# A change to a kernel

A Trainium2 kernel in raw Bass. Each change is traced through the code before it is run; then its result is given, and at the end why.

## The inputs

From the reference program:

~~~python
D_MODEL = 1024
BATCH = 1
SEQ = 512
DEPTH = 2
DEC_BATCH = 8
DEC_SEQ = 1
PAST_LEN = 512
PAGE_SIZE = 128
N_A_LAYERS = DEPTH // 2
N_B_LAYERS = DEPTH - N_A_LAYERS
SSM_EXPAND = 2
SSM_WIDTH = SSM_EXPAND * D_MODEL
SSM_GROUP = 16
SSM_GROUPS = SSM_WIDTH // SSM_GROUP
SSM_STATE = 64
SSM_CHUNK = 128
DT_MIN = 0.001
DT_MAX = 0.1
HEAD_DIM = 64
N_HEADS = D_MODEL // HEAD_DIM
ATTN_WIDTH = N_HEADS * HEAD_DIM
DILATION_GROUPS = ((128, 1), (512, 4), (2048, 16))
N_GROUPS = len(DILATION_GROUPS)
MAX_WINDOW = max(w for w, _ in DILATION_GROUPS)
ALIBI_MAX_EXP = 8.0
RMS_EPS = 1e-6
NEG_INF = -1e30
kernel_name = 'yoco_s5_dilated_alibi_step'
~~~

The reference program's inputs, by name, type and shape:

~~~text
x_prompt: float32 [1, 512, 1024]
x_sample: float32 [8, 1, 1024]
state_s5_re: float32 [1, 8, 128, 64]
state_s5_im: float32 [1, 8, 128, 64]
cache_kv: float32 [8, 512, 2, 16, 64]
a_norm_pre: float32 [1, 1024]
a_w_in: float32 [1, 1024, 4096]
a_lam_re: float32 [1, 128, 64]
a_lam_im: float32 [1, 128, 64]
a_log_dt: float32 [1, 128]
a_b_re: float32 [1, 128, 64, 16]
a_b_im: float32 [1, 128, 64, 16]
a_c_re: float32 [1, 128, 16, 64]
a_c_im: float32 [1, 128, 16, 64]
a_d: float32 [1, 2048]
a_w_glu: float32 [1, 2048, 4096]
a_b_glu: float32 [1, 4096]
a_w_out: float32 [1, 2048, 1024]
a_norm_post: float32 [1, 1024]
kv_norm: float32 [1024]
w_kv: float32 [1024, 2048]
b_norm_pre: float32 [1, 1024]
b_w_in: float32 [1, 1024, 4096]
b_w_out: float32 [1, 1024, 1024]
b_norm_post: float32 [1, 1024]
~~~

## The kernel

This version passes the check below. Parts that the changes do not touch are left out, as marked.

~~~python
import math
from contextlib import ExitStack
import concourse.bass as bass
from concourse import mybir
F32 = mybir.dt.float32
F32R = mybir.dt.float32r
ALU = mybir.AluOpType
ACT = mybir.ActivationFunctionType
AX_X = mybir.AxisListType.X
P = 128
D = 1024
DT = D // P
W2 = 2048
WT = W2 // P
SEQ = 512
NS = 8
TOK = SEQ + NS
CUTS = ((0, 256), (256, TOK))
G = 128
NP = G // 2
CH = 16
ST = 64
L = 8
NC = SEQ // L
EPS = 1e-6
C_FIRST = NC + 1
C_LAST = C_FIRST + NS
# ... lines 28 to 31 left out
N_HEADS = 16
HD = 64
# ... lines 34 to 39 left out
    def at(self, name, shape, offset, dtype=F32):
        size = 4
        for n in shape[1:]:
            size *= n
        size = (size + 31) // 32 * 32
        assert self.base + offset + size <= self.end, (name, offset, size, self.end - self.base)
        return self.nc.alloc_sbuf_tensor_at(name, shape, dtype, offset=self.base + offset), offset + size
class Dense:
    def __init__(self, ctx, nc, mem, name, units):
        def sem(x):
            return nc.alloc_semaphore(f"{name}_{x}")
        self.nc = nc
        self.mem = mem
        self.units = units
# ... lines 54 to 61 left out
    def split_hi(self, act, n, s, turn):
        act.wait_ge(self.landed[s], 16 * (turn + 1))
        act.wait_ge(self.unit_read, n + 1)
        act.activation(self.mem.wh[s][:, :, :], self.mem.raw[s][:, :, :], ACT.Copy).then_inc(self.hi_ready, 1)
    def split_lo(self, pool, n, s):
        pool.wait_ge(self.hi_ready, n + 1)
        pool.tensor_tensor(self.mem.wl[s][:, :, :], self.mem.raw[s][:, :, :],
                           self.mem.wh[s][:, :, :].bitcast(F32), ALU.subtract).then_inc(self.lo_ready, 1)
    def start(self, pe):
        pe.sem_inc(self.unit_read, 2)
        for a in range(2):
            pe.sem_inc(self.acc_free[a], 1)
    def start_raw(self, pool):
        pool.sem_inc(self.lo_ready, 2)
    def wait_tile(self, eng, t):
        eng.wait_ge(self.unit_read, (t + 1) * self.units + 2)
    def multiply(self, pe, n, s, a, xh, xl, k0, first, last):
        nc, mem = self.nc, self.mem
# ... lines 80 to 88 left out
    def tile(self, pe, t, a, turn, xh, xl):
        pe.wait_ge(self.acc_free[a], turn + 1)
# ... lines 91 to 97 left out
def cols(i, n=P):
    return bass.ds(i * n, n)
# ... lines 100 to 113 left out
    mem = Memory(nc)
    o = 0
    mem.ident, o = mem.at("ident", [P, P], o)
    mem.ones, o = mem.at("ones", [P, P], o)
    mem.vec, o = mem.at("vec", [P, NVEC], o)
    mem.cst, o = mem.at("cst", [P, 8], o)
    o = 2048
    mem.xT, o = mem.at("xT", [P, DT, TOK], o)
    mem.acth_at = o
    mem.acth, o = mem.at("act_hi", [P, WT, TOK], o, F32R)
    mem.actl_at = o
    mem.actl, o = mem.at("act_lo", [P, WT, TOK], o, F32R)
    mem.ring_at = o
    mem.raw, mem.wh, mem.wl = [], [], []
# ... lines 128 to 135 left out
    mem.rest = o
    return mem
def setup(nc, mem, ten, dram):
    R = mem.rest
    mem.XH, o = mem.at("XH", [P, C_LAST, 2, NP], R)
    mem.Ct, o = mem.at("Ct", [P, 2, NP, CH], o)
    mem.apow, o = mem.at("apow", [P, L + 1, 2, NP], o)
    mem.p3_at = o
    mem.Bt, o = mem.at("Bt", [P, 2, NP, CH], o)
    mem.cb, o = mem.at("cb", [P, L, 2, NP], o)
    mem.Xs, o = mem.at("Xs", [P, NS, 2, NP], o)
    mem.Ksb, o = mem.at("Ksb", [P, G, CH], o)
    mem.p1_at = o
# ... lines 149 to 162 left out
    with ExitStack() as ctx:
        def sem(x):
            return nc.alloc_semaphore(f"setup_{x}")
        x_in, v_in, c_in, h_in, l_in, b_in = (sem(x) for x in ("x_in", "vec_in", "c_in", "h0_in", "lam_in", "b_in"))
        masks = sem("masks")
        full, free = sem("transposed"), sem("moved")
# ... lines 169 to 209 left out
        def _(pe):
            pe.wait_ge(masks, 3)
            pe.wait_ge(x_in, 16 * 9)
            for f in range(DT):
# ... lines 214 to 217 left out
                nc.tensor.transpose(acc[f % 2][:, SEQ:SEQ + NS], xsam[:, P * f:P * f + P],
                                    mem.ident[0:NS, 0:NS]).then_inc(full, 1)
# ... lines 220 to 240 left out
        def _(act):
            act.wait_ge(l_in, 48)
            act.activation(dtr[:, :], ldt[:, :], ACT.Exp).then_inc(a_out, 1)
            act.wait_ge(a_in, 1)
            act.activation(w[:, 0, :], ls[:, 0, :], ACT.Exp).then_inc(a_out, 1)
# ... lines 246 to 248 left out
        def _(v):
            count = [0]
            def link(ins):
                count[0] += 1
                ins.then_inc(dve, 1)
                v.wait_ge(dve, count[0])
# ... lines 255 to 266 left out
            v.sem_inc(free, 1)
            v.sem_inc(a_in, 1)
            for ri in range(2):
                v.wait_ge(full, 10 + ri)
                v.tensor_copy(mem.Ct[:, ri, :, :], acc[1 - ri][:, :].rearrange("p (c o) -> p c o", o=CH)).then_inc(free, 1)
# ... lines 272 to 287 left out
            v.sem_inc(a_in, 1)
# ... lines 289 to 326 left out
class Norm:
    def __init__(self, ctx, nc, mem, name, at):
        def sem(x):
            return nc.alloc_semaphore(f"{name}_{x}")
        self.nc, self.mem, self.name = nc, mem, name
# ... lines 332 to 339 left out
        self.root, at = mem.at(f"{name}_root", [P, TOK], at)
        self.rstd, at = mem.at(f"{name}_rstd", [P, TOK], at)
# ... lines 342 to 349 left out
    def add(self, pe, f):
# ... lines 351 to 365 left out
    def apply(self, v, gains, first, n0=0):
        mem = self.mem
        def low(f):
            v.wait_ge(self.act_hi, n0 + f + 1)
            v.tensor_tensor(mem.actl[:, first + f, :], self.tmp[f % 2][:, :],
                            mem.acth[:, first + f, :].bitcast(F32), ALU.subtract).then_inc(self.act_lo, 1)
# ... lines 372 to 384 left out
NB = 8
BG = G // NB
BP = BG // 2
def states(nc, mem, ten, dram):
    U = []
# ... lines 390 to 408 left out
    with ExitStack() as ctx:
        def sem(x):
            return nc.alloc_semaphore(f"states_{x}")
# ... lines 412 to 422 left out
        def _(sp):
# ... lines 424 to 426 left out
            def store_and_gather(b, s):
                for i in range(2):
                    sp.wait_ge(u_copied, 2 * b + i + 1)
                    sp.dma_start(su[cols(2 * b + i), :], ust[i][:, :]).then_inc(u_stored, 16)
                sp.wait_ge(u_stored, 32 * b + 64)
                sp.wait_ge(x_full, 4 * b + 4)
                for j in range(L):
                    sp.dma_start(U[s][CH * j:CH * j + CH, :, 0:NC], su_p[j, :, cols(b, BG), :]).then_inc(U_in[s], 16)
                sp.dma_start(U[s][0:CH, :, C_FIRST:C_LAST], su_s[:, cols(b, BG), :]).then_inc(U_in[s], 16)
                sp.dma_start(U[s][P - CH:P, :, C_LAST:UC], su_s[:, cols(b, BG), :]).then_inc(U_in[s], 16)
            sp.sem_inc(u_stored, 32)
# ... lines 438 to 452 left out
        def _(act):
# ... lines 454 to 459 left out
            def copy_u(m, i, b):
# ... lines 461 to 464 left out
                act.sem_inc(dn.acc_free[i], 1)
# ... lines 466 to 481 left out
        def _(v):
            v.sem_inc(mul_done, 1)
# ... lines 484 to 488 left out
            def build(b):
# ... lines 490 to 493 left out
                for z in range(2):
# ... lines 495 to 498 left out
                    v.tensor_tensor(tab[:, :, z, :], t1[:, :, :, :].rearrange("p c j i -> p c (j i)"),
                                    t2[:, :, :, :].rearrange("p c j i -> p c (j i)"),
                                    ALU.subtract if z == 0 else ALU.add).then_inc(mul_done, 1)
# ... lines 502 to 507 left out
            def copy_k(b):
                v.wait_ge(k_full, b + 1)
                v.tensor_copy(mem.Ksb[:, cols(b, BG), :], aux[2][:, 0:BG * CH].rearrange("p (g o) -> p g o", o=CH)).then_inc(k_free, 1)
# ... lines 511 to 528 left out
        def _(pe):
            dn.start(pe)
            pe.sem_inc(x_full, 8)
            pe.sem_inc(x_free, 2)
            pe.sem_inc(tr_free, 2)
# ... lines 534 to 551 left out
            def inputs(b, s, turn):
                pe.wait_ge(U_in[s], 160 * turn + 160)
# ... lines 554 to 575 left out
def gate_and_scan(nc, mem, ten, dram):
# ... lines 577 to 592 left out
    with ExitStack() as ctx:
        def sem(x):
            return nc.alloc_semaphore(f"scan_{x}")
# ... lines 596 to 602 left out
        def _(sp):
            for s in range(2):
                sp.sem_inc(z_stored[s], 16)
            for n in range(2):
                dn.load(sp, n, n, w[:, :, W2 + P * n:W2 + P * n + P])
            for j in range(L):
                sp.dma_start(kk[:, :, 14 - j, :], mem.Ksb[CH * j:CH * j + CH, :, :]).then_inc(k_stored, 16)
            sp.wait_ge(zeroed, 1)
            for t in range(7):
                sp.dma_start(kk[:, :, t, :], zer[0:CH, :, :, :].rearrange("p z c o -> p (z c) o")).then_inc(k_stored, 16)
            def store(m, i):
                sp.wait_ge(z_copied, m + 1)
                sp.dma_start(dram["z"][cols(m), :], zst[i][:, :]).then_inc(z_stored[i], 16)
# ... lines 616 to 622 left out
            for z, (pn, sn) in enumerate((("p_re", "s_re"), ("p_im", "s_im"))):
                sp.dma_start(ten[pn][0, 0, :, :].rearrange("(c e) p -> c (e p)", e=2), srow[:, z, 0, :]).then_inc(s_out, 16)
                sp.dma_start(ten[sn][0, :, :, :].rearrange("s (c e) p -> c s (e p)", e=2), srow[:, z, 1:NS + 1, :]).then_inc(s_out, 16)
# ... lines 626 to 630 left out
        def _(pool):
            dn.start_raw(pool)
            pool.memset(zer[0:CH, :, :, :], 0.0).then_inc(zeroed, 1)
            paired(pool, 0, WT, lambda n, q, h: dn.split_lo(pool, n, q))
        @block.scalar
        def _(act):
            for n in range(2):
                dn.split_hi(act, n, n, 0)
            def silu(m, i, h):
# ... lines 640 to 643 left out
                act.sem_inc(dn.acc_free[i], 1)
# ... lines 645 to 651 left out
        def _(v):
            a8 = mem.apow[:, L, 0, :].unsqueeze(1).broadcast_to([P, 2, NP])
            v.tensor_scalar(a8i[:, 0, :], mem.apow[:, L, 1, :], -1.0, None, ALU.mult)
            v.tensor_copy(a8i[:, 1, :], mem.apow[:, L, 1, :]).then_inc(step, 1)
            v.wait_ge(step, 1)
            with v.Fori(0, NC // 4) as h:
                for q in range(4):
# ... lines 659 to 665 left out
                    v.tensor_tensor(m1[:, :, :], m1[:, :, :], m2[:, :, :], ALU.add).then_inc(step, 1)
                    v.wait_ge(step, 3 * c + 3)
                    v.tensor_tensor(now, now, m1[:, :, :], ALU.add).then_inc(step, 1)
                    v.wait_ge(step, 3 * c + 4)
            count = [0]
            def link(ins):
                count[0] += 1
                ins.then_inc(fin, 1)
                v.wait_ge(fin, count[0])
# ... lines 675 to 684 left out
            v.sem_inc(ended, 1)
# ... lines 686 to 703 left out
def outputs(nc, mem, ten, dram):
    o = mem.p3_at
    T, U, C8, Y = [], [], [], []
    for s in range(2):
        t, o = mem.at(f"toeplitz{s}", [P, BG, P], o)
        T.append(t)
        t, o = mem.at(f"Uy{s}", [P, BG, UC], o)
# ... lines 711 to 713 left out
        t, o = mem.at(f"Y{s}", [P, BG, YC], o)
        Y.append(t)
    o = mem.ring_at
    hb, o = mem.at("h_dense", [P, 2, BP, YC], o)
    t1, o = mem.at("c_t1", [P, BP, L, CH], o)
    t2, o = mem.at("c_t2", [P, BP, L, CH], o)
# ... lines 720 to 729 left out
    su_p = su[:, 0:SEQ].rearrange("(g i) (j c) -> j i g c", i=CH, j=L)
    su_s = su[:, SEQ:TOK].rearrange("(g i) s -> i g s", i=CH)
    sy_p = sy[:, 0:SEQ].rearrange("(g i) (j c) -> j i g c", i=CH, j=L)
    sy_s = sy[:, SEQ:TOK].rearrange("(g i) s -> i g s", i=CH)
    with ExitStack() as ctx:
        def sem(x):
            return nc.alloc_semaphore(f"outputs_{x}")
# ... lines 737 to 750 stand in the diff
                for j in range(L):
# ... lines 752 to 763 stand in the diff
                    sp.dma_start(yt[i][:, :], sy[cols(m), :]).then_inc(y_in[i], 16)
                    sp.wait_ge(skip, m + 1)
                    sp.dma_start(ut[0][:, :], su[cols(m), :]).then_inc(u_in, 16)
# ... lines 767 to 777 stand in the diff
                pool.memset(U[s][:, :, :], 0.0).then_inc(zeroed, 1)
        @block.tensor
        def _(pe):
            pe.sem_inc(y_full, 4)
            def batch(b, s, turn):
                pe.wait_ge(T_in[s], 128 * turn + 128)
                pe.wait_ge(U_in[s], 144 * turn + 144)
                pe.wait_ge(tab, b + 1)
                pe.wait_ge(dense, b + 1)
                for r in range(2):
                    pe.wait_ge(y_copied, 4 * b + 2 * r + 2)
# ... lines 789 to 793 left out
                            for e in range(2):
                                rows = slice(64 * e, 64 * e + 64)
                                ins = nc.tensor.matmul(y[e], C8[s][rows, c, z, :], hb[rows, z, c, :],
                                                       start=False, stop=z == 1)
                    ins.then_inc(y_full, 1)
# ... lines 799 to 824 stand in the diff
        @block.vector
        def _(v):
            v.sem_inc(lo_r, 2)
            v.sem_inc(skip, 1)
            v.sem_inc(mul, 1)
            def build(b, s):
                def power(z):
                    return mem.apow[:, 1:L + 1, z, cols(b, BP)].rearrange("p j c -> p c j").unsqueeze(3).broadcast_to([P, BP, L, CH])
                def c(z):
                    return mem.Ct[:, z, cols(b, BP), :].unsqueeze(2).broadcast_to([P, BP, L, CH])
                v.wait_ge(y_full, 2 * b + 2)
                for z in range(2):
# ... lines 837 to 841 left out
                    if z == 0:
                        v.tensor_tensor(C8[s][:, :, 0, :], a, d, ALU.subtract).then_inc(mul, 1)
                    else:
                        v.scalar_tensor_tensor(C8[s][:, :, 1, :], a, -1.0, d, ALU.mult, ALU.subtract).then_inc(mul, 1)
                v.wait_ge(mul, 6 * b + 7)
                v.wait_ge(y_full, 2 * b + 4)
                for z in range(2):
                    ins = v.tensor_copy(hb[:, z, :, :], mem.XH[:, 0:YC, z, cols(b, BP)].rearrange("p n c -> p c n"))
                ins.then_inc(dense, 1)
                v.wait_ge(dense, b + 1)
                v.sem_inc(tab, 1)
            def add_skip(m, i, turn):
                v.wait_ge(y_in[i], 16 * turn + 16)
                v.wait_ge(u_in, 16 * m + 16)
                v.scalar_tensor_tensor(yt[i][:, :], ut[0][:, :], mem.vec[:, bass.ds(V_D + m, 1)], yt[i][:, :],
                                       ALU.mult, ALU.add).then_inc(skip, 1)
            def low(m, i):
                v.wait_ge(hi_r, m + 1)
                at = bass.ds(m, 1)
                v.tensor_tensor(mem.actl[:, at, :].rearrange("p o n -> p (o n)"), yt[i][:, :],
                                mem.acth[:, at, :].rearrange("p o n -> p (o n)").bitcast(F32), ALU.subtract).then_inc(lo_r, 1)
# ... lines 863 to 876 left out
def glu(nc, mem, ten, dram):
    o = mem.rest
    mem.yh, o = mem.at("y_hi", [P, WT, TOK], o, F32R)
    mem.yl, o = mem.at("y_lo", [P, WT, TOK], o, F32R)
    mem.glu_end = o
# ... lines 882 to 887 left out
    with ExitStack() as ctx:
        def sem(x):
            return nc.alloc_semaphore(f"gate_{x}")
# ... lines 891 to 896 left out
        def _(sp):
            def tile(i, s, h):
                for a in range(2):
                    for u in range(2):
                        at = bass.ds((i + WT) * P - a * W2, P)
                        dn.load(sp, 4 * i + 2 * a + u, u, w[:, 8 * u:8 * u + 8, at])
                sp.wait_ge(prod, i + 1)
                sp.dma_start(zt[s][:, :], dram["z"][cols(i), :]).then_inc(z_in[s], 16)
            sp.sem_inc(prod, 2)
# ... lines 906 to 915 left out
        def _(act):
            def high(i, s):
                act.wait_ge(prod, i + 3)
                act.activation(mem.yh[:, bass.ds(i, 1), :].rearrange("p o n -> p (o n)"), yt[s][:, :], ACT.Copy).then_inc(hi_r, 1)
            def tile(i, s, h, first=False):
                dn.split_hi(act, 4 * i, 0, 2 * i)
                dn.split_hi(act, 4 * i + 1, 1, 2 * i)
                if not first:
                    high(i - 1, 1 - s)
                dn.split_hi(act, 4 * i + 2, 0, 2 * i + 1)
                dn.wait_tile(act, 2 * i)
                act.wait_ge(gated, i)
# ... lines 928 to 933 stand in the diff
            high(WT - 1, 1)
        @block.vector
        def _(v):
            def tile(i, s, h):
                dn.wait_tile(v, 2 * i + 1)
                v.wait_ge(dn.acc_free[0], i + 2)
                v.scalar_tensor_tensor(sg[s][:, :], columns(mem.acc[1]), mem.vec[:, bass.ds(V_BGLU + i, 1)],
                                       sg[s][:, :], ALU.add, ALU.mult).then_inc(dn.acc_free[1], 1)
                v.wait_ge(dn.acc_free[1], i + 2)
                v.sem_inc(gated, 1)
# ... lines 944 to 947 left out
                at = bass.ds(i, 1)
                v.tensor_tensor(mem.yl[:, at, :].rearrange("p o n -> p (o n)"), yt[s][:, :],
                                mem.yh[:, at, :].rearrange("p o n -> p (o n)").bitcast(F32), ALU.subtract).then_inc(lo_r, 1)
            v.sem_inc(lo_r, 2)
            paired(v, 0, WT, tile)
def residual(nc, mem, name, ten_w, units, xh, xl, gains, o_at, norm_at, natural=False):
    ot, o = mem.at(f"{name}_o", [P, DT, TOK], o_at)
    w = blocks(ten_w)
    with ExitStack() as ctx:
        def sem(x):
            return nc.alloc_semaphore(f"{name}_{x}")
        dn = Dense(ctx, nc, mem, name, units)
# ... lines 960 to 963 left out
        def _(sp):
            def tile(m, a, h):
                for u in range(units):
                    s = u if units == 2 else a
                    dn.load(sp, units * m + u, s, w[:, 8 * u:8 * u + 8, cols(m)])
            paired(sp, 0, DT, tile)
        @block.gpsimd
        def _(pool):
            dn.start_raw(pool)
            paired(pool, 0, units * DT, lambda n, q, h: dn.split_lo(pool, n, q))
# ... lines 974 to 987 left out
        def _(v):
            def tile(m, a, h):
                dn.wait_tile(v, m)
                x = ot[:, bass.ds(m, 1), :].rearrange("p o n -> p (o n)")
                if natural:
                    v.tensor_copy(x[:, 0:SEQ].rearrange("p (j c) -> p j c", j=L),
                                  columns(mem.acc[a])[:, 0:SEQ].rearrange("p (c j) -> p j c", j=L))
                    v.tensor_copy(x[:, SEQ:TOK], columns(mem.acc[a])[:, SEQ:TOK]).then_inc(dn.acc_free[a], 1)
# ... lines 996 to 999 left out
            for f in range(DT):
# ... lines 1001 to 1005 left out
                v.tensor_tensor(mem.xT[:, f, :], mem.xT[:, f, :], nm.tmp[f % 2][:, :], ALU.add).then_inc(added, 1)
# ... lines 1007 to 1009 left out
def project(nc, mem, ten, dram):
    o = mem.rest
    mem.kv, o = mem.at("kvT", [P, 2 * DT, TOK], o)
    mem.v_at = mem.rest + DT * TOK * 4
    mem.q, o = mem.at("qT", [P, 3 * DT, TOK], o)
    mem.zb, o = mem.at("zb", [P, DT, TOK], o)
    mem.stat_at = o
    wk, wb = blocks(ten["w_kv"]), blocks(ten["b_w_in"][0, :, :])
    def in_token_order(op, out, tile, a, dn, *func, **scale):
# ... lines 1019 to 1021 left out
        op(x[:, SEQ:TOK], y[:, SEQ:TOK], *func, **scale).then_inc(dn.acc_free[a], 1)
    with ExitStack() as ctx:
        def sem(x):
            return nc.alloc_semaphore(f"proj_{x}")
# ... lines 1026 to 1079 left out
def token_rows(nc, mem, ten, dram):
    o = mem.acth_at
    mem.vnat, o = mem.at("v_block", [P, 4, D], o)
    mem.vres, o = mem.at("v_residue", [P, 4, D], o)
    mem.attn_at = o
    knat, o = mem.at("k_block", [P, 4, D], o)
    mem.kvnew_at = o
    mem.kvnew, o = mem.at("kv_new", [NS, 2, D], o)
    assert o <= mem.rest
    acc = mem.acc
    with ExitStack() as ctx:
        def sem(x):
            return nc.alloc_semaphore(f"rows_{x}")
        full, moved_a, moved_v, stored = sem("full"), sem("moved_act"), sem("moved_dve"), sem("stored")
# ... lines 1094 to 1096 left out
        def target(kind, i):
            return {"kb": knat, "vb": mem.vnat, "vr": mem.vres, "new": mem.kvnew}[kind][:, i, :]
        @block.tensor
        def _(pe):
            for n, (kind, i) in enumerate(rounds):
                if n >= 2:
                    pe.wait_ge(moved_a if n % 2 == 0 else moved_v, n // 2)
                for f in range(DT):
                    src = mem.kv[:, f + (DT if kind[0] == "v" or (kind, i) == ("new", 1) else 0), :]
                    if kind == "new":
                        out, src = acc[n % 2][0:NS, P * f:P * f + P], src[:, SEQ:TOK]
                    else:
                        out = acc[n % 2][:, P * f:P * f + P]
                        src = residue_tokens(src[:, 0:SEQ], i) if kind == "vr" else block_tokens(src[:, 0:SEQ], i)
# ... lines 1111 to 1113 left out
        def _(act):
            for n in range(0, len(rounds), 2):
                rows = NS if rounds[n][0] == "new" else P
                act.wait_ge(full, n + 1)
                act.activation(target(*rounds[n]), acc[0][0:rows, :], ACT.Copy).then_inc(moved_a, 1)
        @block.vector
        def _(v):
            for n in range(1, len(rounds), 2):
                rows = NS if rounds[n][0] == "new" else P
                v.wait_ge(full, n + 1)
# ... lines 1124 to 1131 stand in the diff
                sp.wait_ge(moved_v, 2 * z + 2)
                for b in range(4):
                    sp.dma_start(out[z, P * b:P * b + P, :], x[:, b, :]).then_inc(stored, 16)
# ... lines 1135 to 1141 stand in the diff
    near, o = mem.at("far_nat", [P, 4, N_HEADS, HD + 2], o)
    S, PT = [], []
    for s in range(2):
        t, o = mem.at(f"scores{s}", [P, 4, 2, P], o)
        S.append(t)
    for s in range(2):
        t, o = mem.at(f"probsT{s}", [P, 8, P], o)
        PT.append(t)
    dist, o = mem.at("distances", [P, 4, P], o)
    slope, o = mem.at("slopes", [P, 3 * N_HEADS], o)
# ... lines 1152 to 1160 stand in the diff
    const = ten["constants"]
    with ExitStack() as ctx:
        def sem(x):
            return nc.alloc_semaphore(f"attn_{x}")
# ... lines 1165 to 1171 stand in the diff
        block = ctx.enter_context(nc.Block())
        units = [("far", h) for h in range(N_HEADS)] + [("near", h) for h in range(N_HEADS)]
        @block.sync
# ... lines 1175 to 1184 stand in the diff
                return slice(HD * (h % 2), HD * (h % 2) + HD)
            def scores(n):
                kind, h = units[n]
                if n >= 2:
                    pe.wait_ge(biased, n - 1)
                q, k = mem.q[rows(h), :, 0:SEQ], mem.kv[rows(h), h // 2, 0:SEQ]
                out = acc[n % 2][:, :].rearrange("p (i g k) -> p i g k", i=4, g=2)
                for i in range(4):
                    if kind == "far":
                        for g in range(2):
                            ins = nc.tensor.matmul(out[:, i, g, :], residue_tokens(q[:, DT * (1 + g) + h // 2, :], i),
                                                   residue_tokens(k, i), start=True, stop=True)
                    else:
                        for g in range(2 if i else 1):
# ... lines 1199 to 1205 stand in the diff
                far_unit = kind == "far"
                pe.wait_ge(summed, n + 1)
                if n >= 1:
                    pe.wait_ge(t_moved, 2 * n)
                for i in range(4):
                    nc.tensor.transpose(aux[0][:, P * i:P * i + P], probs[:, i, 0, :], mem.ident[:, :])
                ins = None
                if not far_unit:
                    for i in range(1, 4):
                        ins = nc.tensor.transpose(aux[1][:, P * i:P * i + P], probs[:, i, 1, :], mem.ident[:, :])
# ... lines 1216 to 1221 stand in the diff
                v = mem.vres if far_unit else mem.vnat
                for i in range(4):
                    out = aux[2 + s][:, HD * i:HD * i + HD]
                    two_blocks = not far_unit and i > 0
                    ins = nc.tensor.matmul(out, PT[s][:, i, :], v[:, i, HD * h:HD * h + HD], start=True, stop=not two_blocks)
                    if two_blocks:
# ... lines 1228 to 1236 stand in the diff
            count = [0]
            def link(ins):
                count[0] += 1
                ins.then_inc(dve, 1)
                v.wait_ge(dve, count[0])
            v.wait_ge(c_in, 32)
            def bias(n):
                kind, h = units[n]
                s = n % 2
                src = acc[s][:, :].rearrange("p (i g k) -> p i g k", i=4, g=2)
                v.wait_ge(s_full, n + 1)
                if n >= 2:
                    v.wait_ge(t_full, n - 1)
                if kind == "near":
                    link(v.memset(S[s][:, 0, 1, :], -1e30))
                for g in range(2):
                    if kind == "far":
                        d, sl, i0 = dist[:, 2 + g, :], slope[:, N_HEADS * (1 + g) + h:N_HEADS * (1 + g) + h + 1], 0
                    else:
                        d, sl, i0 = dist[:, g, :], slope[:, h:h + 1], g
                    ins = v.scalar_tensor_tensor(S[s][:, i0:4, g, :], d.unsqueeze(1).broadcast_to([P, 4 - i0, P]), sl,
                                                 src[:, i0:4, g, :], ALU.mult, ALU.add)
                ins.then_inc(biased, 1)
                v.wait_ge(biased, n + 1)
                flat = S[s][:, :, :, :].rearrange("p i g k -> p i (g k)")
                if kind == "far":
# ... lines 1263 to 1275 stand in the diff
                s = n % 2
                v.wait_ge(exped, n + 1)
                if kind == "far":
                    link(v.tensor_tensor(S[s][:, :, 0, :], S[s][:, :, 0, :], S[s][:, :, 1, :], ALU.add))
                v.sem_inc(summed, 1)
                v.wait_ge(t_full, n + 1)
                if kind == "near":
                    v.tensor_copy(PT[s][:, 5:8, :], aux[1][:, P:4 * P].rearrange("p (i q) -> p i q", i=3)).then_inc(t_moved, 1)
                else:
                    v.sem_inc(t_moved, 1)
            def finish(n):
                kind, h = units[n]
                s = n % 2
                v.wait_ge(o_full, n + 1)
                out = aux[2 + s][:, 0:4 * HD].rearrange("p (i d) -> p i d", i=4)
# ... lines 1291 to 1311 stand in the diff
            for n, (kind, h) in enumerate(units):
# ... lines 1313 to 1323 stand in the diff
KEYS = 2 * (P + 1) + 33
def decode_attention(nc, mem, ten, dram):
    o = mem.acth_at
    rows, kT, vT = [], [], []
    for s in range(2):
        pair = []
        for which in range(2):
# ... lines 1331 to 1336 left out
    for which in range(2):
# ... lines 1338 to 1343 left out
    qz, o = mem.at("q_spread", [P, DT, 3, N_HEADS], o)
    drow, o = mem.at("distance_row", [N_HEADS, P + 1], o)
    slope, o = mem.at("slopes_d", [P, 3 * N_HEADS], o)
    assert o <= mem.rest
    o = mem.stat_at
    scol, o = mem.at("slope_column", [N_HEADS, 3], o)
    sc, o = mem.at("d_scores", [P, KEYS], o)
    st, o = mem.at("d_stats", [N_HEADS, 4], o)
    pt, o = mem.at("d_probsT", [P, 3, N_HEADS], o)
    mem.od, o = mem.at("d_out", [P, DT, NS], o)
    acc, aux = mem.acc, mem.aux
    with ExitStack() as ctx:
        def sem(x):
            return nc.alloc_semaphore(f"decode_{x}")
# ... lines 1358 to 1361 left out
        s_full, maxed, exped, normed = sem("scores"), sem("maxed"), sem("exped"), sem("normed")
        p_full, p_moved, o_full, o_moved = sem("probs_transposed"), sem("probs_moved"), sem("out_full"), sem("out_moved")
# ... lines 1364 to 1366 left out
        def _(sp):
            sp.dma_start(slope[:, :], ten["constants"][:, 4 * P:4 * P + 3 * N_HEADS]).then_inc(c_in, 16)
            sp.dma_start(drow[:, 0:P], ten["constants"][0:N_HEADS, 4 * P + 3 * N_HEADS:]).then_inc(c_in, 16)
            cache = ten["cache_kv"].rearrange("s t z h d -> s t z (h d)")
            v_new = ten["s_kv"][:, SEQ - 1, 1, :, :].rearrange("s h d -> s (h d)")
            def load(s, q, h):
                sp.wait_ge(o_full, s + 1)
                row = cache[bass.ds(s, 1), :, :, :].rearrange("s t z n -> (s t) z n")
                sp.dma_start(rows[q][0][:, :, :], row[SEQ - P:SEQ, :, :]).then_inc(r_in[q], 16)
                sp.dma_start(rows[q][1][:, :, :], row[0:SEQ - 3:4, :, :]).then_inc(r_in[q], 16)
                sp.dma_start(vs[q][:, :], v_new[bass.ds(s, 1), :]).then_inc(r_in[q], 16)
# ... lines 1378 to 1384 left out
        def _(pe):
            pe.sem_inc(o_full, 2)
            pe.sem_inc(k_moved_a, 1)
            pe.sem_inc(k_moved_v, 1)
# ... lines 1389 to 1394 left out
            def sequence(s, q, turn):
                pe.wait_ge(r_in[q], 48 * turn + 48)
                for which, moved in ((0, k_moved_a), (1, k_moved_v)):
                    pe.wait_ge(moved, s + 1)
# ... lines 1399 to 1425 left out
        def _(act):
            def sequence(s, q, turn):
                act.wait_ge(k_full, 2 * s + 1)
                act.activation(kt[0][:, :, 0:P], acc[0][:, :].rearrange("p (f n) -> p f n", f=DT), ACT.Copy)
                act.activation(kt[0][:, :, P:P + 1], mem.kv[:, 0:DT, bass.ds(SEQ + s, 1)], ACT.Copy).then_inc(k_moved_a, 1)
                act.wait_ge(maxed, s + 2)
                act.activation(sc[0:N_HEADS, :], sc[0:N_HEADS, :], ACT.Exp, bias=st[:, 1:2], accum_out=st[:, 2:3]).then_inc(exped, 1)
            paired(act, 0, NS, sequence)
        @block.vector
        def _(v):
            v.wait_ge(zeroed, 3)
            v.wait_ge(s_full, 1)
            v.tensor_copy(scol[:, 0:1], aux[0][0:N_HEADS, 0:1]).then_inc(dve, 1)
            v.tensor_scalar(scol[:, 1:3], aux[0][0:N_HEADS, 1:3], 4.0, None, ALU.mult).then_inc(dve, 1)
            v.wait_ge(dve, 2)
            v.sem_inc(maxed, 1)
            def sequence(s, q, turn):
                base = 8 * s + 2
                def link(ins, n):
                    ins.then_inc(dve, 1)
                    v.wait_ge(dve, base + n)
# ... lines 1447 to 1456 left out
                v.tensor_copy(kt[1][:, :, P:P + 1], mem.kv[:, 0:DT, bass.ds(SEQ + s, 1)]).then_inc(k_moved_v, 1)
# ... lines 1458 to 1464 left out
                v.sem_inc(maxed, 1)
# ... lines 1466 to 1470 left out
                v.sem_inc(normed, 1)
                v.wait_ge(p_full, s + 1)
                v.tensor_copy(pt[:, 0:2, :], aux[1][:, 0:2 * P].rearrange("p (a h) -> p a h", a=2)[:, :, 0:N_HEADS])
                v.tensor_copy(pt[0:1, 2, :], aux[1][0:1, 2 * P:2 * P + N_HEADS]).then_inc(p_moved, 1)
# ... lines 1475 to 1481 left out
def gate_output(nc, mem, ten, dram):
# ... lines 1483 to 1488 left out
    with ExitStack() as ctx:
        def sem(x):
            return nc.alloc_semaphore(f"gate_o_{x}")
# ... lines 1492 to 1502 left out
        def _(v):
            def low(f):
                v.wait_ge(hi, f + 1)
                v.tensor_tensor(mem.actl[:, f, :], y[f % 2][:, :], mem.acth[:, f, :].bitcast(F32), ALU.subtract).then_inc(lo, 1)
            for f in range(DT):
# ... lines 1508 to 1511 left out
                v.tensor_tensor(y[f % 2][:, 0:SEQ], aux[f % 4][:, :], mem.zb[:, f, 0:SEQ], ALU.mult).then_inc(prod, 1)
# ... lines 1513 to 1523 left out
def write_y(nc, mem, ten, dram):
    yo, o = mem.at("y_rows", [P, 4, D], mem.acth_at)
    ys, o = mem.at("y_sample_rows", [NS, D], o)
    acc = mem.acc
    with ExitStack() as ctx:
        def sem(x):
            return nc.alloc_semaphore(f"write_{x}")
        full, moved_a, moved_v, stored = sem("transposed"), sem("moved_act"), sem("moved_dve"), sem("stored")
        block = ctx.enter_context(nc.Block())
        @block.tensor
        def _(pe):
            for n in range(5):
                if n >= 2:
                    pe.wait_ge(moved_a if n % 2 == 0 else moved_v, n // 2)
                for f in range(DT):
                    if n < 4:
                        out, src = acc[n % 2][:, P * f:P * f + P], mem.xT[:, f, P * n:P * n + P]
                    else:
                        out, src = acc[0][0:NS, P * f:P * f + P], mem.xT[:, f, SEQ:TOK]
# ... lines 1543 to 1545 left out
        def _(act):
            for n in (0, 2, 4):
# ... lines 1548 to 1550 left out
                else:
                    act.activation(ys[:, :], acc[0][0:NS, :], ACT.Copy).then_inc(moved_a, 1)
# ... lines 1553 to 1558 left out
        def _(sp):
            yp = ten["y_prompt"][0, :, :].rearrange("(c j) d -> j c d", j=L)
            for n in range(4):
                sp.wait_ge(moved_a if n % 2 == 0 else moved_v, n // 2 + 1)
                for i in range(2):
                    sp.dma_start(yp[2 * n + i], yo[64 * i:64 * i + 64, n, :]).then_inc(stored, 16)
# ... lines 1565 to 1570 stand in the diff
OUTS = [("y_prompt", (1, SEQ, D)), ("y_sample", (NS, 1, D)), ("p_re", (1, 1, G, ST)), ("p_im", (1, 1, G, ST)),
        ("p_kv", (1, SEQ, 2, N_HEADS, HD)), ("s_re", (1, NS, G, ST)), ("s_im", (1, NS, G, ST)),
        ("s_kv", (NS, SEQ, 2, N_HEADS, HD))]
def trunk(nc, ten, phases=99):
    mem = plan(nc)
    dram = {
        "u": nc.dram_tensor("scratch_u", (W2, TOK), F32, kind="Internal").ap(),
        "y": nc.dram_tensor("scratch_y", (W2, TOK), F32, kind="Internal").ap(),
        "z": nc.dram_tensor("scratch_z", (W2, TOK), F32, kind="Internal").ap(),
        "k": nc.dram_tensor("scratch_k", (CH, G, 15 * CH), F32, kind="Internal").ap(),
    }
# ... lines 1582 to 1587 stand in the diff
            with nc.cleanup_on_exit():
                for f in group:
                    f(nc, mem, ten, dram)
    return mem
def constants(np):
    far = np.float32(-1e30)
# ... lines 1594 to 1596 left out
    tabs = [np.where(own <= 0, own, far), np.where(prev >= -P, prev, far),
            np.where(own <= 0, 4 * own, far),
            np.where((own <= 0) & (own % 4 == 0), 4 * own, far)]
    slopes = np.broadcast_to(np.array(SLOPE, np.float64).reshape(1, 3 * N_HEADS), (P, 3 * N_HEADS))
    row = np.broadcast_to((n[None, :] - P), (P, P))
    return np.concatenate(tabs + [slopes, row], axis=1).astype(np.float32)
def kernel(**inputs):
# ... lines 1604 to 1607 left out
    arrays, ten = {}, {}
    for name in INS:
        a = np.ascontiguousarray(inputs[name])
        arrays[name] = a
        ten[name] = nc.dram_tensor(name, a.shape, mybir.dt.from_np(a.dtype), kind="ExternalInput").ap()
    arrays["constants"] = constants(np)
    ten["constants"] = nc.dram_tensor("constants", arrays["constants"].shape, F32, kind="ExternalInput").ap()
    for name, shape in OUTS:
        ten[name] = nc.dram_tensor(name, shape, F32, kind="ExternalOutput").ap()
# ... lines 1617 to 1619 left out
~~~

## The check

Each version is built for the chip and then run in the instruction-level simulator with its race detector on. The run must end, and the outputs must be finite and agree with the reference within bounds. A version can fail by a data race, a semaphore race, a deadlock, NaN or inf, wrong values, a read of memory that it has not written, or a refusal by the build. The simulator fills memory that was never written with NaN and refuses most reads of bytes that still belong to an earlier tile. The race detector takes semaphore waits and drains, with what follows from them, as order. Queue order serves between TensorE's matmuls and transposes, except in the row-tile case below; on another engine it does not order a compute instruction's write after an earlier compute instruction's read, whatever the distance. It also counts as data races, when nothing orders them, two engines on one PSUM bank and 32-partition quadrant, reads included; two matmuls from different row tiles of one tiling mode into one bank and quadrant; and two Pool instructions in which different Q7 cores both read or both write the same 16 partitions, the cores being counted from each operand's start partition. A wait on an engine's compute instruction covers its earlier compute instructions. Most reads of SBUF or PSUM bytes last written under another tensor's name are refused, padding included.

## Change 1, to the kernel above

~~~diff
--- before.py
+++ after.py
@@ -737,14 +737,16 @@
         zeroed = sem("zeroed")
         T_in = [sem("T_in0"), sem("T_in1")]
         U_in = [sem("U_in0"), sem("U_in1")]
-        y_full, y_copied, y_stored = sem("y_full"), sem("y_copied"), sem("y_stored")
+        y_full, y_copied = sem("y_full"), sem("y_copied")
+        y_stored = [sem("y_stored0"), sem("y_stored1")]
         y_in, u_in = [sem("y_in0"), sem("y_in1")], sem("u_in")
         mul, tab, dense = sem("mul_done"), sem("tab_ready"), sem("h_dense")
         skip, gel, hi_r, lo_r = sem("skip_added"), sem("gelu_done"), sem("hi_ready"), sem("lo_ready")
         block = ctx.enter_context(nc.Block())
         @block.sync
         def _(sp):
-            sp.sem_inc(y_stored, 288)
+            for s in range(2):
+                sp.sem_inc(y_stored[s], 16)
             sp.wait_ge(zeroed, 2)
             def load(b, s):
                 sp.wait_ge(y_full, 2 * b + 2)
@@ -752,12 +754,8 @@
                     sp.dma_start(T[s][CH * j:CH * j + CH, :, :], kk[:, cols(b, BG), CH * (7 - j):CH * (15 - j)]).then_inc(T_in[s], 16)
                     sp.dma_start(U[s][CH * j:CH * j + CH, :, 0:NC], su_p[j, :, cols(b, BG), :]).then_inc(U_in[s], 16)
                 sp.dma_start(U[s][0:CH, :, C_FIRST:C_LAST], su_s[:, cols(b, BG), :]).then_inc(U_in[s], 16)
-            def regroup(b, s):
-                sp.wait_ge(y_copied, 4 * b + 8)
-                for j in range(L):
-                    sp.dma_start(sy_p[j, :, cols(b, BG), :], Y[s][CH * j:CH * j + CH, :, 0:NC]).then_inc(y_stored, 16)
-                sp.dma_start(sy_s[:, cols(b, BG), :], Y[s][0:CH, :, C_FIRST:C_LAST]).then_inc(y_stored, 16)
-                sp.wait_ge(y_stored, 144 * b + 432)
+            def fetch(b, s, turn):
+                sp.wait_ge(y_stored[s], 144 * turn + 160)
                 for i in range(2):
                     m = 2 * b + i
                     sp.wait_ge(lo_r, m + 1)
@@ -767,11 +765,11 @@
             load(0, 0)
             load(1, 1)
             def batch(b, q, h):
-                regroup(b - 2, q)
+                fetch(b - 2, q, h - 1)
                 load(b, q)
             paired(sp, 2, NB, batch)
-            regroup(NB - 2, 0)
-            regroup(NB - 1, 1)
+            fetch(NB - 2, 0, NB // 2 - 1)
+            fetch(NB - 1, 1, NB // 2 - 1)
         @block.gpsimd
         def _(pool):
             for s in range(2):
@@ -799,26 +797,33 @@
             paired(pe, 0, NB, batch)
         @block.scalar
         def _(act):
-            def copy_y(b, s):
-                act.wait_ge(y_stored, 144 * b + 144)
+            def copy_y(b, s, turn):
+                act.wait_ge(y_stored[s], 144 * turn + 16)
                 for r in range(2):
                     act.wait_ge(y_full, 2 * b + 5 + r)
                     for e in range(2):
                         act.activation(Y[s][:, 8 * r:8 * r + 8, :].rearrange("p (c e) n -> p e c n", e=2)[:, e, :, :],
                                        aux[2 * r + e][:, :].rearrange("p (g n) -> p g n", g=4)[:, :, 0:YC],
                                        ACT.Copy).then_inc(y_copied, 1)
+            def store_y(b, s):
+                act.wait_ge(y_copied, 4 * b + 8)
+                for j in range(L):
+                    act.dma_start(sy_p[j, :, cols(b, BG), :], Y[s][CH * j:CH * j + CH, :, 0:NC]).then_inc(y_stored[s], 16)
+                act.dma_start(sy_s[:, cols(b, BG), :], Y[s][0:CH, :, C_FIRST:C_LAST]).then_inc(y_stored[s], 16)
             def gelu(m, i):
                 act.wait_ge(skip, m + 2)
                 act.activation(yt[i][:, :], yt[i][:, :], ACT.Gelu_apprx_tanh).then_inc(gel, 1)
                 act.wait_ge(gel, m + 1)
                 act.activation(mem.acth[:, bass.ds(m, 1), :].rearrange("p o n -> p (o n)"), yt[i][:, :], ACT.Copy).then_inc(hi_r, 1)
             act.sem_inc(y_copied, 4)
-            copy_y(0, 0)
-            copy_y(1, 1)
+            for b in range(2):
+                copy_y(b, b, 0)
+                store_y(b, b)
             def batch(b, q, h):
                 for i in range(2):
                     gelu(2 * b - 4 + i, i)
-                copy_y(b, q)
+                copy_y(b, q, h)
+                store_y(b, q)
             paired(act, 2, NB, batch)
             for m in range(WT - 4, WT):
                 gelu(m, m % 2)
@@ -928,6 +933,9 @@
                 act.activation(sg[s][:, :], columns(mem.acc[0]), ACT.Sigmoid,
                                bias=mem.vec[:, bass.ds(V_BGLU + WT + i, 1)]).then_inc(dn.acc_free[0], 1)
                 dn.split_hi(act, 4 * i + 3, 1, 2 * i + 1)
+                if s == 1:
+                    act.dma_start(ten["s_kv"][bass.ds(h, 1), 0:SEQ - 1, :, :, :],
+                                  ten["cache_kv"][bass.ds(h, 1), 1:SEQ, :, :, :]).then_inc(mem.cache_moved, 16)
             act.sem_inc(gated, 1)
             tile(0, 0, 0, True)
             paired(act, 1, WT, tile)
@@ -1124,8 +1132,6 @@
                 v.tensor_copy(target(*rounds[n]), acc[1][0:rows, :]).then_inc(moved_v, 1)
         @block.sync
         def _(sp):
-            for s in range(NS):
-                sp.dma_start(ten["s_kv"][s, 0:SEQ - 1, :, :, :], ten["cache_kv"][s, 1:SEQ, :, :, :]).then_inc(stored, 16)
             out = ten["p_kv"][0, :, :, :, :].rearrange("t z h d -> z t (h d)")
             for z, x in enumerate((knat, mem.vnat)):
                 sp.wait_ge(moved_a, 2 * z + 2)
@@ -1135,7 +1141,8 @@
             sp.wait_ge(moved_a, 7)
             sp.wait_ge(moved_v, 7)
             sp.dma_start(ten["s_kv"][:, SEQ - 1, :, :, :].rearrange("s z h d -> s z (h d)"), mem.kvnew[:, :, :]).then_inc(stored, 16)
-            sp.wait_ge(stored, 16 * 17)
+            sp.wait_ge(stored, 16 * 9)
+HALVES = ((0, 12), (12, N_HEADS))
 def attention(nc, mem, ten, dram):
     o = mem.attn_at
     far, o = mem.at("far_res", [P, 4, N_HEADS, HD + 2], o)
@@ -1152,9 +1159,9 @@
     assert o <= mem.rest
     mem.o_nat, _ = mem.at("o_nat", [P, 4, D], mem.v_at)
     o = mem.stat_at
-    nmax, o = mem.at("neg_max", [P, 2, 4], o)
-    e12, o = mem.at("far_scale", [P, 2, 4], o)
-    l0, o = mem.at("near_sum", [P, 2, 4], o)
+    nmax, o = mem.at("neg_max", [P, 4, 4], o)
+    e12, o = mem.at("far_scale", [P, 4, 4], o)
+    l0, o = mem.at("near_sum", [P, 4, 4], o)
     den, o = mem.at("denominator", [P, 2, 4], o)
     on, o = mem.at("joined", [P, 4, HD], o)
     aux, acc = mem.aux, mem.acc
@@ -1165,7 +1172,7 @@
         c_in = sem("constants_in")
         s_full, biased, maxed, exped, summed = sem("scores"), sem("biased"), sem("maxed"), sem("exped"), sem("summed")
         t_full, t_moved, o_full, o_moved = sem("transposed"), sem("t_moved"), sem("out_full"), sem("out_moved")
-        moved = sem("far_moved")
+        moved = [sem("far_moved0"), sem("far_moved1")]
         dve = sem("dve_chain")
         scale = sem("far_scale_ready")
         ready = sem("scale_ask")
@@ -1175,10 +1182,12 @@
         def _(sp):
             sp.dma_start(dist[:, :, :], const[:, 0:4 * P].rearrange("p (a k) -> p a k", a=4)).then_inc(c_in, 16)
             sp.dma_start(slope[:, :], const[:, 4 * P:4 * P + 3 * N_HEADS]).then_inc(c_in, 16)
-            sp.wait_ge(o_moved, N_HEADS)
-            for r in range(4):
-                for b in range(4):
-                    sp.dma_start(near[r:r + 4 * 31 + 1:4, b, :, :], far[32 * b:32 * b + 32, r, :, :]).then_inc(moved, 16)
+            for part, (h0, h1) in enumerate(HALVES):
+                sp.wait_ge(o_moved, h1)
+                for r in range(4):
+                    for b in range(4):
+                        sp.dma_start(near[r:r + 4 * 31 + 1:4, b, h0:h1, :],
+                                     far[32 * b:32 * b + 32, r, h0:h1, :]).then_inc(moved[part], 16)
         @block.tensor
         def _(pe):
             def rows(h):
@@ -1199,7 +1208,7 @@
                             ins = nc.tensor.matmul(out[:, i, g, :], block_tokens(q[:, h // 2, :], i),
                                                    block_tokens(k, i - g), start=True, stop=True)
                 ins.then_inc(s_full, 1)
-            def products(n):
+            def transposes(n):
                 kind, h = units[n]
                 s = n % 2
                 probs = S[s]
@@ -1216,6 +1225,10 @@
                 else:
                     ins = nc.tensor.transpose(aux[1][:, 0:P], probs[:, 0, 0, :], mem.ident[:, :])
                 ins.then_inc(t_full, 1)
+            def products(n):
+                kind, h = units[n]
+                s = n % 2
+                far_unit = kind == "far"
                 pe.wait_ge(t_moved, 2 * n + 2)
                 if n >= 2:
                     pe.wait_ge(o_moved, n - 1)
@@ -1228,9 +1241,11 @@
                         ins = nc.tensor.matmul(out, PT[s][:, 4 + i, :], v[:, i - 1, HD * h:HD * h + HD], start=False, stop=True)
                 ins.then_inc(o_full, 1)
             scores(0)
+            scores(1)
             for n in range(len(units)):
-                if n + 1 < len(units):
-                    scores(n + 1)
+                transposes(n)
+                if n + 2 < len(units):
+                    scores(n + 2)
                 products(n)
         @block.vector
         def _(v):
@@ -1263,13 +1278,13 @@
                     m = far[:, :, h, HD:HD + 1].rearrange("p i o -> p (i o)")
                     link(v.tensor_reduce(m, flat, AX_X, ALU.max))
                 else:
-                    if h == 0:
-                        v.wait_ge(moved, 16 * 16)
-                    m = nmax[:, s, :]
+                    if h in HALVES[0][:1] + HALVES[1][:1]:
+                        v.wait_ge(moved[h > 0], 16 * 16)
+                    m = nmax[:, n % 4, :]
                     link(v.tensor_reduce(m, flat, AX_X, ALU.max))
                     link(v.tensor_tensor(m, m, near[:, :, h, HD:HD + 1].rearrange("p i o -> p (i o)"), ALU.max))
-                    link(v.tensor_tensor(e12[:, s, :], near[:, :, h, HD:HD + 1].rearrange("p i o -> p (i o)"), m, ALU.subtract))
-                link(v.tensor_scalar(nmax[:, s, :], m, -1.0, None, ALU.mult))
+                    link(v.tensor_tensor(e12[:, n % 4, :], near[:, :, h, HD:HD + 1].rearrange("p i o -> p (i o)"), m, ALU.subtract))
+                link(v.tensor_scalar(nmax[:, n % 4, :], m, -1.0, None, ALU.mult))
                 v.sem_inc(maxed, 1)
             def after(n):
                 kind, h = units[n]
@@ -1291,21 +1306,21 @@
                 if kind == "far":
                     v.tensor_copy(far[:, :, h, 0:HD], out).then_inc(o_moved, 1)
                     return
-                link(v.tensor_tensor(den[:, s, :], e12[:, s, :], near[:, :, h, HD + 1:HD + 2].rearrange("p i o -> p (i o)"), ALU.mult))
-                link(v.tensor_tensor(den[:, s, :], den[:, s, :], l0[:, s, :], ALU.add))
-                v.tensor_tensor(on[:, :, :], near[:, :, h, 0:HD], e12[:, s, :].unsqueeze(2).broadcast_to([P, 4, HD]), ALU.mult)
+                link(v.tensor_tensor(den[:, s, :], e12[:, n % 4, :], near[:, :, h, HD + 1:HD + 2].rearrange("p i o -> p (i o)"), ALU.mult))
+                link(v.tensor_tensor(den[:, s, :], den[:, s, :], l0[:, n % 4, :], ALU.add))
+                v.tensor_tensor(on[:, :, :], near[:, :, h, 0:HD], e12[:, n % 4, :].unsqueeze(2).broadcast_to([P, 4, HD]), ALU.mult)
                 link(v.reciprocal(den[:, s, :], den[:, s, :]))
                 link(v.tensor_tensor(on[:, :, :], on[:, :, :], out, ALU.add))
                 link(v.tensor_tensor(mem.o_nat[:, :, HD * h:HD * h + HD], on[:, :, :],
                                      den[:, s, :].unsqueeze(2).broadcast_to([P, 4, HD]), ALU.mult))
                 v.sem_inc(o_moved, 1)
+            bias(0)
             for n in range(len(units)):
-                if units[n] == ("near", 0):
+                if n + 1 < len(units):
+                    bias(n + 1)
+                after(n)
+                if n >= 1:
                     finish(n - 1)
-                bias(n)
-                if n >= 1 and units[n] != ("near", 0):
-                    finish(n - 1)
-                after(n)
             finish(len(units) - 1)
         @block.scalar
         def _(act):
@@ -1313,11 +1328,11 @@
                 s = n % 2
                 act.wait_ge(maxed, n + 1)
                 for i in range(4):
-                    acc_out = far[:, i, h, HD + 1:HD + 2] if kind == "far" else l0[:, s, i:i + 1]
+                    acc_out = far[:, i, h, HD + 1:HD + 2] if kind == "far" else l0[:, n % 4, i:i + 1]
                     ins = act.activation(S[s][:, i, :, :].rearrange("p g k -> p (g k)"), S[s][:, i, :, :].rearrange("p g k -> p (g k)"),
-                                         ACT.Exp, bias=nmax[:, s, i:i + 1], accum_out=acc_out)
+                                         ACT.Exp, bias=nmax[:, n % 4, i:i + 1], accum_out=acc_out)
                 if kind == "near":
-                    ins = act.activation(e12[:, s, :], e12[:, s, :], ACT.Exp)
+                    ins = act.activation(e12[:, n % 4, :], e12[:, n % 4, :], ACT.Exp)
                 ins.then_inc(exped, 1)
                 act.wait_ge(t_full, n + 1)
                 act.activation(PT[s][:, 0:4, :], aux[0][:, :].rearrange("p (i q) -> p i q", i=4), ACT.Copy).then_inc(t_moved, 1)
@@ -1565,6 +1580,7 @@
             sp.wait_ge(moved_a, 3)
             sp.dma_start(ten["y_sample"][:, 0, :], ys[:, :]).then_inc(stored, 16)
             sp.wait_ge(stored, 16 * 9)
+            sp.wait_ge(mem.cache_moved, 16 * NS)
 INS = ["x_prompt", "x_sample", "state_s5_re", "state_s5_im", "cache_kv", "a_norm_pre", "a_w_in", "a_lam_re",
        "a_lam_im", "a_log_dt", "a_b_re", "a_b_im", "a_c_re", "a_c_im", "a_d", "a_w_glu", "a_b_glu", "a_w_out",
        "a_norm_post", "kv_norm", "w_kv", "b_norm_pre", "b_w_in", "b_w_out", "b_norm_post"]
@@ -1582,6 +1598,7 @@
     with ExitStack() as ctx:
         mem.acc = [ctx.enter_context(nc.psum_tensor(f"acc{a}", [P, 1024], F32)) for a in range(2)]
         mem.aux = [ctx.enter_context(nc.psum_tensor(f"aux{a}", [P, 512], F32)) for a in range(4)]
+        mem.cache_moved = nc.alloc_semaphore("cache_moved")
         parts = (setup, states, gate_and_scan, outputs, glu, ssm_out,
                  project, token_rows, attention, decode_attention, gate_output, attn_out, write_y)[:phases]
         for group in (parts[:6], parts[6:]):
~~~

### Trace

1. Hunks in order.
- outputs: `y_stored` becomes two semaphores, each started at 16. `regroup` loses its stores and becomes `fetch`. `store_y` issues the same nine DMAs from ACT.
- glu: ACT copies the cache to `s_kv`, on `mem.cache_moved`, when `s == 1`.
- token_rows: eight copies go, and the total becomes 16 * 9.
- attention: `nmax`, `e12`, `l0` get four slots; `moved` splits in two by `HALVES`; PE and VectorE orders are rotated.
- write_y waits for `cache_moved` at 128. trunk allocates it before the groups.

2. Does the `y_stored` arithmetic close? Slot s starts at 16 and gains 9 * 16 = 144 per batch. `act.wait_ge(y_stored[s], 144 * turn + 16)` is 16 at turn 0, 160 at turn 1 (b = 2, 3) and 448 at turn 3 (b = 6, 7). `fetch` waits for 144 * turn + 160, so 160 for b = 0 and 592 = 16 + 4 * 144 for b = 6. Each threshold is the full sum of the issued increments, so a partial landing cannot meet it. The next store on a slot is issued only after ACT's own wait for that full sum. ACT's first store follows its wait for 16, which only SP's `sem_inc` can supply.

3. This needs `h` to be b // 2 in `paired(..., 2, NB, batch)`. The body of `paired` is left out. PE passes its third argument as `turn` from start 0, which fits a half index, but the start-2 case is not printed.

4. Does the ACT store read finished `Y` bytes? `y_copied` starts at 4 and gains 4 per batch, so after batch b it is 4b + 8, exactly the wait in `store_y`. The DMA therefore does not depend on ACT queue order. The later overwrite of `Y[s]` in `copy_y` waits for the stores' completions. The Trainium skill's DMA page says only the full increment of 16 means landed data; nine full increments are required here.

5. What did the removal of `regroup` take away? Its `y_copied` wait moved into `store_y`, and its store-complete wait into `fetch`. `load(b, q)` still waits y_full 2b + 2, and T and U are not Y. Rows `sy[cols(m)]` for m = 2b, 2b + 1 are the 256 rows of batch b, written from slot b % 2, the slot that `fetch` waits on. At b = 2 ACT does gelu(0), gelu(1), then `copy_y(2)`. SP does fetch(0), which ACT's earlier stores satisfy, then load(2), which feeds PE. No cycle appears on the printed lines, and the elided vector sequence is unchanged.

6. Are there eight cache copies, each of a different row? `tile(0, 0, 0, True)` has s = 0; `high(WT - 1, 1)` at the end agrees with s being the parity of i. So s == 1 at i = 1, 3, ..., 15: eight DMAs, 8 * 16 = 128 = 16 * NS. With h = i // 2 the rows are 0 to 7. An ACT DMA is HWDGE, and DRAM to DRAM without a cast is an ordinary copy. The rows 0:SEQ-1 are disjoint from the later `kvnew` write to SEQ-1 and from the decode read `ten["s_kv"][:, SEQ - 1, 1, :, :]`, so the copy may stay in flight until write_y.

7. Could the first group's cleanup clear `cache_moved` while copies are running? It is allocated before the `for group` loop, hence outside each `cleanup_on_exit`. The body of that cleanup is not printed, so this remains an exposure rather than a finding. token_rows: 2 * 4 + 1 = 9 stores, matching 16 * 9.

8. Attention, PE order: scores(0), scores(1), transposes(0), scores(2), products(0), transposes(1), and so on. VectorE: bias(0), then bias(n+1), after(n), finish(n-1).
- n = 0: bias(1) needs s_full 2, given by scores(1). after(0) gives summed 1, then transposes(0). scores(2) needs biased 1; products(0) needs t_moved 2.
- n = 15: bias(16) needs t_full 15, after transposes(14), and s_full 17, from scores(16), issued in PE trip 14 with biased 15. Both precede after(15).
- n = 31: there is no bias(32); after(31), finish(30), finish(31) remain.
- products(n) needs o_moved n-1, from finish(n-2) in VectorE trip n-1. The chain always points backwards, so there is no cycle.

9. Are S, acc, PT and aux reused safely? bias(n+1) overwrites S[(n-1)%2] after t_full n, so transposes(n-1) have finished; after(n-1) waited exped n, so ScalarE has too. scores(n+2) writes acc[n%2] after biased n+1, so bias(n) has read it. bias(n+1) may read acc[(n+1)%2] meanwhile, which is in other banks. transposes(n) write aux[0] and aux[1] after t_moved 2n, covering both movers. PT[s] of unit n is written after t_full n+1, which covers products(n-2), earlier in PE order. aux[2+s] waits o_moved n-1.

10. Can a mixture of ACT and VectorE increments meet a `t_moved` wait? Unit n+1 increments need t_full n+2, whose transposes follow products(n) on PE. At 2n + 2 the only available increments are two per unit through n, so the mixture is impossible.

11. Do two adjacent scores hit one bank from different row tiles? Row start is 64 * (h % 2), and h has the parity of n, also at n = 16. acc[0] thus gets row tile 0 and acc[1] row tile 64: separate tensors of two banks each.

12. Are four statistic slots enough? When bias(n+1) writes its slot, the previous user is unit n-3. Its exponential is covered by exped, and finish(n-3) ran two trips earlier with linked waits after its e12 and l0 reads. ScalarE's l0 write follows maxed, incremented by VectorE after those reads. Unit n-1's e12, read by finish(n-1) after bias(n+1), is in another slot; two slots would have collided.

13. Space: 64 + 64 + 64 + 32 + 1024 = 1248 bytes from `stat_at`, against decode's 32 + 1184 + 32 + 192 + 256 = 1696 there. It fits.

14. Do the partial far copies read finished heads? o_moved 12 follows finish(11), and VectorE had waited exped 12, so values, maxima and sums of heads 0 to 11 are ordered. Later writes go to heads 12 and above, bytes outside 0:12. Each part issues sixteen DMAs, 256, on its own semaphore. bias(16) waits moved[0], reachable because o_moved is 14 after trip 14. bias(28), in trip 27, waits moved[1]; finish(15) ran in trip 16. Near heads 0 to 11 touch only part 0.

15. Weighing: no printed line yields a race, a cycle or a wrong slot. The riskiest access is the far_nat copy of heads 0:12 while later heads still run, closed by `sp.wait_ge(o_moved, h1)` and `v.wait_ge(moved[h > 0], 16 * 16)`. The residual doubt is the unseen `paired` index and the cleanup between groups. The forecast is a pass.

Verdict before the run: it passes the check (chance of passing: 82 in 100).

### Result

The version passed the check.

## Why change 1 passed

A near version failed with a data race:

~~~text
RaceCondition: Single-core race (core 0)
WRITE(far_scale_5835) without proper synchronization with prior op READ(far_scale_5835) which is DVE instruction #1040, but this WRITE is only synchronized with DVE instructions through #1038.
Prior Instruction I-6990 : DVE TensorTensor wait:S[attn_out_full]>=17 out=[dt.float32@denominator_5837_set:[[8, 128], [1, 4]]] in=[dt.float32@far_scale_5835_set:[[8, 128], [1, 4]], dt.float32@far_nat_5826_set+65:[[4224, 128], [1056, 4]]] op=AluOpType.mult  update:S[attn_dve_chain]++1
[cut]
~~~

From that version to this one:

~~~diff
--- before.py
+++ after.py
@@ -1160,7 +1160,7 @@
     mem.o_nat, _ = mem.at("o_nat", [P, 4, D], mem.v_at)
     o = mem.stat_at
-    nmax, o = mem.at("neg_max", [P, 2, 4], o)
-    e12, o = mem.at("far_scale", [P, 2, 4], o)
-    l0, o = mem.at("near_sum", [P, 2, 4], o)
+    nmax, o = mem.at("neg_max", [P, 4, 4], o)
+    e12, o = mem.at("far_scale", [P, 4, 4], o)
+    l0, o = mem.at("near_sum", [P, 4, 4], o)
     den, o = mem.at("denominator", [P, 2, 4], o)
     on, o = mem.at("joined", [P, 4, HD], o)
@@ -1281,9 +1281,9 @@
                     if h in HALVES[0][:1] + HALVES[1][:1]:
                         v.wait_ge(moved[h > 0], 16 * 16)
-                    m = nmax[:, s, :]
+                    m = nmax[:, n % 4, :]
                     link(v.tensor_reduce(m, flat, AX_X, ALU.max))
                     link(v.tensor_tensor(m, m, near[:, :, h, HD:HD + 1].rearrange("p i o -> p (i o)"), ALU.max))
-                    link(v.tensor_tensor(e12[:, s, :], near[:, :, h, HD:HD + 1].rearrange("p i o -> p (i o)"), m, ALU.subtract))
-                link(v.tensor_scalar(nmax[:, s, :], m, -1.0, None, ALU.mult))
+                    link(v.tensor_tensor(e12[:, n % 4, :], near[:, :, h, HD:HD + 1].rearrange("p i o -> p (i o)"), m, ALU.subtract))
+                link(v.tensor_scalar(nmax[:, n % 4, :], m, -1.0, None, ALU.mult))
                 v.sem_inc(maxed, 1)
             def after(n):
@@ -1307,7 +1307,7 @@
                     v.tensor_copy(far[:, :, h, 0:HD], out).then_inc(o_moved, 1)
                     return
-                link(v.tensor_tensor(den[:, s, :], e12[:, s, :], near[:, :, h, HD + 1:HD + 2].rearrange("p i o -> p (i o)"), ALU.mult))
-                link(v.tensor_tensor(den[:, s, :], den[:, s, :], l0[:, s, :], ALU.add))
-                v.tensor_tensor(on[:, :, :], near[:, :, h, 0:HD], e12[:, s, :].unsqueeze(2).broadcast_to([P, 4, HD]), ALU.mult)
+                link(v.tensor_tensor(den[:, s, :], e12[:, n % 4, :], near[:, :, h, HD + 1:HD + 2].rearrange("p i o -> p (i o)"), ALU.mult))
+                link(v.tensor_tensor(den[:, s, :], den[:, s, :], l0[:, n % 4, :], ALU.add))
+                v.tensor_tensor(on[:, :, :], near[:, :, h, 0:HD], e12[:, n % 4, :].unsqueeze(2).broadcast_to([P, 4, HD]), ALU.mult)
                 link(v.reciprocal(den[:, s, :], den[:, s, :]))
                 link(v.tensor_tensor(on[:, :, :], on[:, :, :], out, ALU.add))
@@ -1329,9 +1329,9 @@
                 act.wait_ge(maxed, n + 1)
                 for i in range(4):
-                    acc_out = far[:, i, h, HD + 1:HD + 2] if kind == "far" else l0[:, s, i:i + 1]
+                    acc_out = far[:, i, h, HD + 1:HD + 2] if kind == "far" else l0[:, n % 4, i:i + 1]
                     ins = act.activation(S[s][:, i, :, :].rearrange("p g k -> p (g k)"), S[s][:, i, :, :].rearrange("p g k -> p (g k)"),
-                                         ACT.Exp, bias=nmax[:, s, i:i + 1], accum_out=acc_out)
+                                         ACT.Exp, bias=nmax[:, n % 4, i:i + 1], accum_out=acc_out)
                 if kind == "near":
-                    ins = act.activation(e12[:, s, :], e12[:, s, :], ACT.Exp)
+                    ins = act.activation(e12[:, n % 4, :], e12[:, n % 4, :], ACT.Exp)
                 ins.then_inc(exped, 1)
                 act.wait_ge(t_full, n + 1)
~~~

The riskiest spot is `e12` under the rotated VectorE order. Trip n now runs `bias(n + 1)`, `after(n)`, `finish(n - 1)`, so unit n+1 has its statistics written before unit n-1's are read for the last time. With slot `s`, units n+1 and n-1 share a slot.

The near version's message shows this. The prior READ, the `den` multiply waiting on `attn_out_full` 17, is in `finish(16)`. The unsynchronized WRITE is likely ScalarE's `ACT.Exp` on `e12` for unit 18. Its own wait is `maxed` 19, which `bias(18)` gives before `finish(16)`; ScalarE's earlier wait for `t_full` 18 reaches only the `summed` increment in `after(17)`, which also precedes `finish(16)`. The message does not name it, but a write ordered only through #1038 fits these releases.

Slots `n % 4` put unit 18 in slot 2 and unit 16 in slot 0. Unit 20, the next user of slot 0, is written from trip 19, two trips after `finish(16)`. The linked waits there cover the unlinked `on` read as well, since a wait on an engine's compute instruction covers its earlier compute instructions.

The kernel before the change ran `bias(n)`, `finish(n - 1)`, `after(n)` (at the first near unit `finish(n - 1)` came first), so `finish(n - 1)` preceded `bias(n + 1)` and two slots sufficed. The deciding rule, from the check and this message, is that a compute instruction's write needs a wait or a drain, or what follows from them, covering the earlier read.

On a chip. No chip run of this version is shown, and a pass in the simulator leaves that open.

The trace in hindsight. The forecast was right. Step 12 decided it: it names unit n-3 as the slot's previous user, places `finish(n-3)` two trips earlier, and says "two slots would have collided". The near version failed on `far_scale`, one of those buffers. Steps 3 and 6 rested on the left-out body of `paired`, and step 7 left the unprinted cleanup open. The pass settles, for the simulator, that these indices and the early `cache_moved` allocation work.

To carry over. When software pipelining moves the production of unit n+1 ahead of the last use of unit n-1, check every small per-unit buffer for slots enough to keep those units apart. Count writes by another engine that an early semaphore releases.
